# A change to a kernel

A Trainium2 kernel in raw Bass. Each change is traced through the code before it is run; then its result is given, and at the end why.

## The inputs

From the reference program:

~~~python
D_MODEL = 1024
BATCH = 1
SEQ = 1024
DEPTH = 2
ROPE_THETA = 10000.0
NORM_EPS = 1e-6
Q_BLOCK = 128
DIFF_HEADS = 4
DIFF_HEAD_DIM = 64
DIFF_QK_WIDTH = DIFF_HEADS * 2 * DIFF_HEAD_DIM
DIFF_WIDTH = DIFF_HEADS * 2 * DIFF_HEAD_DIM
DIFF_SUBLN_EPS = 1e-5
MLA_HEADS = 4
MLA_NOPE_DIM = 64
MLA_ROPE_DIM = 32
MLA_V_DIM = 64
MLA_Q_RANK = 256
MLA_KV_RANK = 128
MLA_WIDTH = MLA_HEADS * MLA_V_DIM
RET_HEADS = 4
RET_QK_DIM = 64
RET_V_DIM = 64
RET_CHUNK = 128
RET_QK_WIDTH = RET_HEADS * RET_QK_DIM
RET_WIDTH = RET_HEADS * RET_V_DIM
RET_GN_EPS = 1e-6
MIX_WIDTH = DIFF_WIDTH + MLA_WIDTH + RET_WIDTH
IN_SIZES = (DIFF_QK_WIDTH, DIFF_QK_WIDTH, DIFF_WIDTH,
            MLA_Q_RANK, MLA_KV_RANK, MLA_ROPE_DIM,
            RET_QK_WIDTH, RET_QK_WIDTH, RET_WIDTH, RET_WIDTH)
IN_COLS = sum(IN_SIZES)
FFN_HIDDEN = -(-8 * D_MODEL // (3 * 256)) * 256
kernel_name = "hybrid_diff_mla_retention_block"
_drawn_inputs = setup_inputs
def setup_inputs(seed: int = 0) -> dict:
    key = jax.random.key(seed)
    ks = jax.random.split(key, 24)
    f32 = jnp.float32
    L = DEPTH
    def dense(k, shape, fan_in):
        return jax.random.normal(k, shape, f32) * (fan_in ** -0.5)
    def gain(k, shape):
        return 1.0 + 0.01 * jax.random.normal(k, shape, f32)
    x = jax.random.normal(ks[0], (BATCH, SEQ, D_MODEL), f32)
    positions = (jnp.arange(SEQ, dtype=jnp.int32)[None, :]
                 + jax.random.randint(ks[1], (BATCH, 1), 0, 1024, dtype=jnp.int32))
    return {
        "x": x,
        "positions": positions,
        "attn_norm": gain(ks[2], (L, D_MODEL)),
        "w_in": dense(ks[3], (L, D_MODEL, IN_COLS), D_MODEL),
        "diff_lam_q1": 0.1 * jax.random.normal(ks[4], (L, DIFF_HEAD_DIM), f32),
        "diff_lam_k1": 0.1 * jax.random.normal(ks[5], (L, DIFF_HEAD_DIM), f32),
        "diff_lam_q2": 0.1 * jax.random.normal(ks[6], (L, DIFF_HEAD_DIM), f32),
        "diff_lam_k2": 0.1 * jax.random.normal(ks[7], (L, DIFF_HEAD_DIM), f32),
        "diff_subln": gain(ks[8], (L, 2 * DIFF_HEAD_DIM)),
        "mla_q_norm": gain(ks[9], (L, MLA_Q_RANK)),
        "mla_w_uq": dense(ks[10], (L, MLA_Q_RANK, MLA_HEADS * (MLA_NOPE_DIM + MLA_ROPE_DIM)), MLA_Q_RANK),
        "mla_kv_norm": gain(ks[11], (L, MLA_KV_RANK)),
        "mla_w_ukv": dense(ks[12], (L, MLA_KV_RANK, MLA_HEADS * (MLA_NOPE_DIM + MLA_V_DIM)), MLA_KV_RANK),
        "ret_gn_w": gain(ks[13], (L, RET_WIDTH)),
        "ret_gn_b": 0.01 * jax.random.normal(ks[14], (L, RET_WIDTH), f32),
        "w_out": dense(ks[15], (L, MIX_WIDTH, D_MODEL), MIX_WIDTH),
        "ffn_norm": gain(ks[16], (L, D_MODEL)),
        "w_gate": dense(ks[17], (L, D_MODEL, FFN_HIDDEN), D_MODEL),
        "w_up": dense(ks[18], (L, D_MODEL, FFN_HIDDEN), D_MODEL),
        "w_down": dense(ks[19], (L, FFN_HIDDEN, D_MODEL), FFN_HIDDEN),
        "final_norm": gain(ks[20], (D_MODEL,)),
    }
def setup_inputs(seed=0):
    import zlib
    import numpy as np
    out = dict(_drawn_inputs(seed))
    spreads = {}
    factors = {'attn_norm': 3.706,
     'diff_subln': 7.842,
     'mla_q_norm': 8.0,
     'mla_kv_norm': 8.0,
     'ret_gn_w': 8.0,
     'ret_gn_b': 8.0,
     'ffn_norm': 6.233,
     'final_norm': 5.914}
    for name, (base, spread) in spreads.items():
        noise = np.random.default_rng([zlib.crc32(name.encode()), seed]).standard_normal(out[name].shape)
        drawn = base * np.exp(spread * noise) if base else spread * noise
        out[name] = jnp.asarray(drawn.astype(out[name].dtype))
    for name, factor in factors.items():
        out[name] = (out[name] * factor).astype(out[name].dtype)
    return out
~~~

## The kernel

This version passes the check below. Parts that the changes do not touch are left out, as marked.

~~~python
import math
from contextlib import ExitStack
import numpy as np
import concourse.bass as bass
from concourse import mybir
F32 = mybir.dt.float32
F32R = mybir.dt.float32r
I32 = mybir.dt.int32
ALU = mybir.AluOpType
ACT = mybir.ActivationFunctionType
AX_X = mybir.AxisListType.X
P = 128
DEPTH = 2
SEQ = 1024
D = 1024
T = SEQ // P
KD = D // P
DESC = range(T - 1, -1, -1)
DIFF_HEADS, DIFF_DIM = 4, 64
MLA_HEADS, NOPE, ROPE, MLA_V = 4, 64, 32, 64
MLA_QK = NOPE + ROPE
# ... lines 22 to 26 left out
PAIRS = HALF // P
KH = KD // 2
DIFF_W = DIFF_HEADS * 2 * DIFF_DIM
RET_W = RET_HEADS * RET_DIM
COL_DQ, COL_DK, COL_DV = 0, DIFF_W, 2 * DIFF_W
# ... lines 32 to 40 left out
CH_DIFF, CH_MLA, CH_UKV, CH_RET, CH_OUT, CHUNKS = 0, 4, 5, 6, 8, 10
# ... lines 42 to 47 left out
NORM2_RINGS = 2 * KD + 2
RING = 2 * KD + 4 * (T + PT_RINGS) + (T + 4 * (2 * T + PT_RINGS)) + 2 * T + 2 * KD + NORM2_RINGS
# ... lines 50 to 72 stand in the diff
    for a in range(MLA_HEADS * T + 3):
        if 0 <= a - 1 < MLA_HEADS * T:
            ring += groups_of_four(T - 1 - (a - 1) % T)
        if 0 <= a - 3 < MLA_HEADS * T:
            ring += 1
            back[a - 3] = ring
        if a + T < MLA_HEADS * T:
            ring += 1
# ... lines 81 to 87 stand in the diff
    s_exp=2 * DIFF_HEADS * T + MLA_HEADS * T,
    inv_sum=ATT_UNITS, lam_ratio=DIFF_HEADS * T, p_ready=DIFF_HEADS * T, pv_done=ATT_UNITS, o_free=ATT_UNITS,
# ... lines 90 to 92 left out
    m_qrope=T, m_cn=T,
# ... lines 94 to 106 left out
SUM_CREDIT, STEP_CREDIT, X_CREDIT = 1, 1, T
# ... lines 108 to 112 left out
DN_STEPS = 7 * PAIRS
# ... lines 114 to 142 left out
def hybrid_block_kernel(nc, x, positions, attn_norm, w_in, diff_lam_q1, diff_lam_k1, diff_lam_q2, diff_lam_k2,
# ... lines 144 to 153 left out
    HT, WSLOT, XREG, EREG, MREG, CREG = 0, 64 * KB, 128 * KB, 160 * KB, 176 * KB, 200 * KB
    def sb(name, shape, dt, at):
        return nc.alloc_sbuf_tensor_at(name, shape, dt, offset=base + at)
# ... lines 157 to 163 left out
    w_diff = [weight(f"w_diff{i}", [P, KD, 3 * P], slots[i]) for i in range(2)]
# ... lines 165 to 197 left out
    m_q = sb("m_q", [P, T, MLA_HEADS, MLA_QK], F32, MREG)
    m_k = sb("m_k", [P, T, MLA_HEADS, MLA_QK], F32, MREG + 12 * KB)
    m_z = sb("m_z", [P, T, MLA_COLS], F32, slots[1] + 16 * KB)
    ct_hi = [sb(f"ct_hi{i}", [P, 3, P], F32R, slots[1] + (12, 29)[i] * KB) for i in range(2)]
# ... lines 202 to 209 stand in the diff
    gn_b = sb("gn_b", [P, RET_W], F32, HT + 63 * KB)
    rt_hi = [sb(f"rt_hi{i}", [P, 2, P], F32R, HT + (56 + i) * KB) for i in range(3)]
    rt_lo = [sb(f"rt_lo{i}", [P, 2, P], F32R, HT + (59 + i) * KB) for i in range(3)]
    rk_hi = [sb(f"rk_hi{i}", [P, P], F32R, EREG + 10 * KB + 512 * i) for i in range(2)]
    rk_lo = [sb(f"rk_lo{i}", [P, P], F32R, EREG + 11 * KB + 512 * i) for i in range(2)]
# ... lines 215 to 283 left out
    cos_m = keep("cos_m", [P, T, 16])
    sin_m = keep("sin_m", [P, T, 2, 16])
# ... lines 286 to 331 left out
    with ctx:
        ctx.enter_context(nc.allow_non_contiguous_dma(reason="columns of gains and positions, a few KB"))
        banks = ctx.enter_context(nc.psum_tensor("banks", [P, 8, 512], F32))
        S = {name: ctx.enter_context(nc.semaphore(name)) for name in PER}
# ... lines 336 to 347 left out
        def tile_of(unit):
            return T - 1 - unit % T
        DIFF_UNITS = DIFF_HEADS * T
# ... lines 351 to 369 left out
        def _(sp):
# ... lines 371 to 380 left out
            for L in range(DEPTH):
                def arrives(dst, src, name):
                    sp.dma_start(dst, src).then_inc(S[name], 16)
# ... lines 384 to 389 left out
                def load_columns(chunk, w, starts, width):
                    src = w_in[L].rearrange("(k p) n -> p k n", p=P)
                    for i, start in enumerate(starts):
                        arrives(w[:, :, i * width:(i + 1) * width], src[:, :, start:start + width],
                                f"w_in{slot(chunk)}")
                def load_diff(h):
                    load_columns(h, w_diff[h % 2][2], [c + h * P for c in (COL_DQ, COL_DK, COL_DV)], P)
                def load_ret(p):
                    load_columns(CH_RET + p, w_ret[2], [COL_RET + i * RET_W + p * P for i in range(4)], P)
# ... lines 399 to 406 stand in the diff
                    sp.wait_ge(S["x_done"], L * PER["x_done"] + done)
                    arrives(x_dram.rearrange("(t p) d -> p t d", p=P)[:, tiles, :], X[:, tiles, :], f"x_saved{half}")
# ... lines 409 to 523 left out
                for i in range(A_RING, DN_STEPS):
# ... lines 525 to 528 left out
                    load_a(i)
                    if i in rest:
# ... lines 531 to 536 stand in the diff
            sp.wait_ge(S["gu"], DEPTH * PER["gu"])
            sp.wait_ge(S["a_out"], DEPTH * PER["a_out"])
            sp.dma_start(final_gain[:], final_norm.partition_broadcast(P)).then_inc(S["final_in"], 16)
            for i, t in enumerate(NORM_TILES):
# ... lines 541 to 548 left out
        def _(pe):
# ... lines 550 to 560 left out
            def first_half(layer):
                pe.wait_ge(S["n_xn"], layer * PER["n_xn"] + T // 2)
# ... lines 563 to 569 left out
            for L in range(DEPTH):
                ring, freed = [KD], [0]
                def ring_empty():
                    if ring[0] > freed[0]:
                        pe.wait_ge(S["tr_free"], L * PER["tr_free"] + ring[0])
                    freed[0] = ring[0]
# ... lines 576 to 588 left out
                def project(u, t, chunk, w, n, parts=(0, 1)):
                    if 0 in parts:
                        pe.wait_ge(S["w_hi"], L * PER["w_hi"] + PARTS * (chunk + 1))
# ... lines 592 to 598 stand in the diff
                            pe.wait_ge(S["z_free"], L * PER["z_free"] + u - 1)
                    bank = banks[:, z_bank(u), 0:n]
                    for part in parts:
                        pairs = [pair for k in range(part * KD // 2, (part + 1) * KD // 2) for pair in
                                 split((ht_hi[:, k, tokens(t)], ht_lo[:, k, tokens(t)]), (w[0][:, k, :], w[1][:, k, :]))]
                        mm = products(bank, pairs, first=part == 0, last=part == 1)
# ... lines 605 to 613 stand in the diff
                        tr.then_inc(S["tr_done"], 1)
                def diff_project(u, part):
                    if 0 <= u < DIFF_UNITS:
                        project(u, tile_of(u), u // T, w_diff[u // T % 2], 3 * P, (part,))
# ... lines 618 to 678 left out
                def mla_up(u):
                    pe.wait_ge(S["w_hi"], L * PER["w_hi"] + CH_UKV + 1)
                    pe.wait_ge(S["w_lo"], L * PER["w_lo"] + CH_UKV)
# ... lines 682 to 690 left out
                    products(banks[:, 2 * (u % 2), 0:MLA_HEADS * MLA_QK], pairs)
                    products(banks[:, 2 * (u % 2) + 1, :], split((hi[:, 2, :], lo[:, 2, :]), (w_ukv[0][:], w_ukv[1][:])))\
                        .then_inc(S["u_done"], 1)
                for a in DIFF_STEPS:
# ... lines 695 to 700 stand in the diff
                    if a == DIFF_UNITS:
# ... lines 702 to 711 stand in the diff
                        pe.wait_ge(S["z_free"], L * PER["z_free"] + min(DIFF_UNITS, a + T - 1))
# ... lines 713 to 715 left out
                def mla_transpose(u):
                    h, t = u // T, tile_of(u)
                    if h == 0:
                        pe.wait_ge(S["m_qrope"], L * PER["m_qrope"] + u + 1)
# ... lines 720 to 983 left out
        def _(act):
# ... lines 985 to 990 left out
            act.activation(cos_m[:], cosarg[:, :, 32:48], ACT.Sin).then_inc(S["tab_act"], 1)
# ... lines 992 to 999 left out
            def high_first(layer):
                act.wait_ge(S["params_in"], layer * PER["params_in"] + PER["params_in"])
# ... lines 1002 to 1005 left out
            def weights_first(layer):
                act.wait_ge(S["w_in0"], layer * PER["w_in0"] + 16 * 3)
                for i in range(PARTS):
                    k = slice(i * KD // PARTS, (i + 1) * KD // PARTS)
                    act.activation(w_diff[0][0][:, k, :], w_diff[0][2][:, k, :], ACT.Copy).then_inc(S["w_hi"], 1)
# ... lines 1011 to 1014 left out
            for L in range(DEPTH):
                ring = [KD]
                def round_ring():
                    ring[0] += 1
                    act.wait_ge(S["tr_done"], L * PER["tr_done"] + ring[0])
                    return ring[0] - 1
                def round_weights(chunk, n_in, parts, whole=PARTS):
                    act.wait_ge(S[f"w_in{slot(chunk)}"], L * PER[f"w_in{slot(chunk)}"] + n_in)
                    for hi, raw in parts:
                        act.activation(hi, raw, ACT.Copy).then_inc(S["w_hi"], PARTS // whole)
                def square_rows(norm, i, t, ready, n):
                    act.wait_ge(S[ready], L * PER[ready] + n)
                    if norm * T + i:
                        act.wait_ge(S["n_sq"], L * PER["n_sq"] + norm * T + i)
# ... lines 1029 to 1035 left out
                def weights(chunk, parts=range(PARTS)):
# ... lines 1037 to 1040 left out
                    elif chunk == CH_UKV:
                        act.wait_ge(S["w_gain"], L * PER["w_gain"] + 1)
# ... lines 1043 to 1047 left out
                    step = KD // PARTS
                    round_weights(chunk, 16 * n, [(w[0][:, i * step:(i + 1) * step, :], w[2][:, i * step:(i + 1) * step, :])
                                                  for i in parts])
# ... lines 1051 to 1058 stand in the diff
                def diff_v(u):
                    if Z_MLA <= u < Z_MLA + T:
# ... lines 1061 to 1112 left out
                def mla_up(u):
# ... lines 1114 to 1120 left out
                    act.activation(m_v[:, t, :, 0, :], kvb[:, :, NOPE:], ACT.Copy).then_inc(S["m_vhi"], 1)
                    act.activation(m_q[:, t, :, 0:NOPE], qb[:, :, 0:NOPE], ACT.Copy)
                    act.activation(m_k[:, u, :, 0:NOPE], kvb[:, :, 0:NOPE], ACT.Copy).then_inc(S["m_nope"], 1)
                act.wait_ge(S["x_saved1"], L * PER["x_saved1"] + 16)
                for a in DIFF_STEPS:
# ... lines 1126 to 1128 left out
                    if 0 <= a - 1 < DIFF_UNITS:
                        high_probs(a - 1, tile_of(a - 1))
                    if DIFF_UNITS - 1 <= a <= DIFF_UNITS:
# ... lines 1132 to 1146 stand in the diff
                    if a == DIFF_UNITS:
                        mla_up(0)
# ... lines 1149 to 1349 left out
                act.wait_ge(S["u_c"], L * PER["u_c"] + PER["u_c"])
# ... lines 1351 to 1357 stand in the diff
                        for j in range(4):
                            act.activation(d_s1[:, j, :], banks[:, j, :], ACT.Copy).then_inc(S["d_s1"], 1)
                if L + 1 < DEPTH:
# ... lines 1361 to 1363 left out
            for i, t in enumerate(NORM_TILES):
                act.wait_ge(S["x_done"], (DEPTH - 1) * PER["x_done"] + X_CREDIT + i + 1)
# ... lines 1366 to 1373 left out
        def _(dve):
            dve.sem_inc(S["x_done"], X_CREDIT)
            dve.sem_inc(S["db_sum"], SUM_CREDIT)
# ... lines 1377 to 1392 left out
            for bits in (5, 13, 30, 50):
                part = round(left * 2.0 ** bits) / 2.0 ** bits
# ... lines 1395 to 1401 left out
            def scale_first(layer, half):
                dve.wait_ge(S["n_rstd"], layer * PER["n_rstd"] + (1 if half else 2))
                for j in range(4):
                    t = 4 * half + j
                    dve.tensor_scalar((rows if half else rows1)[:, j, :], X[:, t, :], row_rstd[:, t:t + 1], None, ALU.mult)\
                        .then_inc(S["n_xn"], 1)
            def low_first(layer, blocks):
                for k in blocks:
                    dve.wait_ge(S["tr_hi"], layer * PER["tr_hi"] + k + 1)
                    at_ = tokens(4, 4)
# ... lines 1412 to 1418 stand in the diff
                w.then_inc(S["w_lo0"], 1)
            dve.wait_ge(S["params_in"], PER["params_in"])
            scale_first(0, 1)
# ... lines 1422 to 1425 left out
            for L in range(DEPTH):
                ring, high = [KD], [KD]
# ... lines 1428 to 1432 left out
                def scale_rows(tiles, roots, halves=(rows, rows1)):
                    for t in tiles:
                        dve.wait_ge(S["n_rstd"], L * PER["n_rstd"] + roots)
                        dve.tensor_scalar(halves[t // 4][:, t % 4, :], X[:, t, :], row_rstd[:, t:t + 1], None, ALU.mult)\
                            .then_inc(S["n_xn"], 1)
# ... lines 1438 to 1448 left out
                for m in range(2):
                    if m:
                        dve.wait_ge(S["lam"], L * PER["lam"] + 1)
                    dve.tensor_tensor_reduce(lam_prod[:], lam_vec[:, 2 * m, :], lam_vec[:, 2 * m + 1, :], 1.0, 0.0, ALU.mult,
                                             ALU.add, lam_sum[:, m:m + 1]).then_inc(S["lam"], 1)
                def lambdas():
                    dve.wait_ge(S["lam"], L * PER["lam"] + 3)
                    dve.tensor_tensor(neg_lam[:], lam_exp[:, 1:2], lam_exp[:, 0:1], ALU.subtract).then_inc(S["lam"], 1)
                    dve.wait_ge(S["lam"], L * PER["lam"] + 4)
# ... lines 1458 to 1465 stand in the diff
                                                 ht_hi[:, k, at_].bitcast(F32), ALU.mult, ALU.subtract).then_inc(S["tr_free"], 1)
                def rotate(z, a, b, t):
                    dve.tensor_tensor(a[:].rearrange("p v s d -> p (v s) d"), z.rearrange("p (v d) -> p v d", d=32),
                                      cos_d[:, t, :].unsqueeze(1).to_broadcast([P, 8, 32]), ALU.mult)
                    return dve.tensor_tensor(b[:], z.rearrange("p (v s d) -> p v s d", v=4, s=2)[:, :, ::-1, :],
                                             sin_d[:, t].unsqueeze(1).to_broadcast([P, 4, 2, 32]), ALU.mult)
                def diff_rotate(u):
# ... lines 1473 to 1478 left out
                    rotate(bank[:, 0:2 * P], rope_a[u % 2], rope_b[u % 2], tile_of(u)).then_inc(S["rope_ab"], 1)
# ... lines 1480 to 1521 left out
                def take_output(dst, bank, width):
                    dve.tensor_reduce(dst, bank[:, 0:2 * width].rearrange("p (c d) -> p d c", c=2), AX_X, ALU.add).then_inc(S["o_free"], 1)
# ... lines 1524 to 1527 left out
                def mla_latents(half):
                    units = slice(4 * half, 4 * half + 4)
                    tiles = slice(4 - 4 * half, T - 4 * half)
                    dve.wait_ge(S["m_rstd"], L * PER["m_rstd"] + half + 1)
                    for u in range(T)[units]:
                        dve.tensor_scalar(m_z[:, u, 0:Q_RANK], m_z[:, u, 0:Q_RANK], m_rs[:, 0, u:u + 1], None, ALU.mult)
                        dve.tensor_scalar(m_z[:, u, Q_RANK:Q_RANK + KV_RANK], m_z[:, u, Q_RANK:Q_RANK + KV_RANK], m_rs[:, 1, u:u + 1],
                                          None, ALU.mult).then_inc(S["m_cn"], 1)
                    zr = m_z[:, units, Q_RANK + KV_RANK:MLA_COLS].rearrange("p u (s d) -> p u s d", s=2)
                    dve.tensor_tensor(mk_a[:, units], zr, cos_m[:, tiles, :][:, ::-1, :].unsqueeze(2).to_broadcast([P, 4, 2, 16]), ALU.mult)
                    dve.tensor_tensor(mk_b[:, units], zr[:, :, ::-1, :], sin_m[:, tiles][:, ::-1], ALU.mult).then_inc(S["m_kab"], 1)
# ... lines 1539 to 1542 left out
                for a in DIFF_STEPS:
# ... lines 1544 to 1549 left out
                        diff_maxima(a)
                    if 0 <= a - 1 < DIFF_UNITS:
# ... lines 1552 to 1563 stand in the diff
                        diff_maxima(a)
                    if 0 <= a < DIFF_UNITS:
                        combine(a)
                    if a == DIFF_UNITS - 2:
                        mla_latents(0)
                def mla_up(u):
                    t = tile_of(u)
                    dve.wait_ge(S["m_nope"], L * PER["m_nope"] + u + 1)
# ... lines 1572 to 1581 stand in the diff
                    t = tile_of(u)
                    r = low_ring()
# ... lines 1584 to 1598 left out
                def mla_back(a):
                    if 0 <= a < MLA_UNITS:
                        ring[0] += 1
                        dve.wait_ge(S["tr_done"], L * PER["tr_done"] + ring[0])
                        dve.wait_ge(S["o_out"], L * PER["o_out"] + DIFF_UNITS + a - 1)
# ... lines 1604 to 1613 stand in the diff
                        mla_low(u - 4)
# ... lines 1615 to 1631 left out
                def ret_inner(n):
# ... lines 1633 to 1638 left out
                    dve.tensor_tensor(r_at[:].rearrange("p (j n) -> p j n", j=2), banks[:, 0:2, 0:P], causal[:].unsqueeze(1).to_broadcast([P, 2, P]), ALU.mult).then_inc(S["r_at"], 1)
# ... lines 1640 to 1650 left out
                def ret_take(n):
# ... lines 1652 to 1655 left out
                    dve.tensor_reduce(r_sum[m % 3][:, i], banks[:, RET_OUT[0]:RET_OUT[1] + 1, 0:P].rearrange("p j (c d) -> p j d c", c=2),
                                      AX_X, ALU.add).then_inc(S["r_take"], 1)
# ... lines 1658 to 1717 left out
                def gu_sums(m, g, has_before):
# ... lines 1719 to 1722 left out
                    done = L * PER["f_sum"] + g * 8 + 4 * m
# ... lines 1724 to 1789 left out
                def gate_up(g, has_before, has_next):
                    for m in range(2):
# ... lines 1792 to 1799 left out
                        dve.tensor_tensor(u2[m][:], u1[m][:], b[1], ALU.add).then_inc(S["u_s2"], 1)
# ... lines 1801 to 1806 left out
                        dve.tensor_tensor(u3[m][:], u1[m][:], b[1], ALU.add).then_inc(S["u_s3"], 1)
# ... lines 1808 to 1815 left out
                        dve.tensor_tensor(u1[m][:], u3[m][:], b[2], ALU.add).then_inc(S["u_u1"], 1)
# ... lines 1817 to 1827 left out
                        dve.tensor_tensor(u2[m][:], u2[m][:], b[2], ALU.add).then_inc(S["u_c"], 1)
                def activation_sums(g):
                    after("a_1", g, 1, 1)
                    after("a_0", g, 1, 1)
                    done = L * PER["a_sum"] + g * 4
                    dve.tensor_tensor(as3[:], a0[0][:], a1[0][:], ALU.subtract).then_inc(S["a_sum"], 1)
                    dve.tensor_tensor(a1[0][:], a1[0][:], a1[1][:], ALU.add).then_inc(S["a_sum"], 1)
                    dve.wait_ge(S["a_sum"], done + 2)
                    dve.tensor_tensor(as2[:], a1[0][:], a0[0][:], ALU.subtract).then_inc(S["a_sum"], 1)
                    dve.wait_ge(S["a_sum"], done + 3)
# ... lines 1838 to 1845 left out
                def sums_down(i):
# ... lines 1847 to 1849 left out
                    done = L * PER["db_sum"] + dn_sums(i) + SUM_CREDIT
                    if p == 6:
# ... lines 1852 to 1854 left out
                        dve.tensor_tensor(wd11[:, k, :], wd(WD12, k), wd11[:, k, :], ALU.subtract).then_inc(S["db_sum"], 1)
                        dve.wait_ge(S["db_sum"], done - 1)
                        dve.tensor_tensor(raw, wd(WD22, k), wd11[:, k, :], ALU.subtract).then_inc(S["db_sum"], 1)
                    elif p == 7:
                        dve.tensor_tensor(raw, wd(WD22, k), wd(WD12, k), ALU.subtract).then_inc(S["db_sum"], 1)
                    elif p == 4:
                        dve.tensor_tensor(raw, wd(WD22, k), wd11[:, k, :], ALU.subtract).then_inc(S["db_sum"], 1)
                        dve.wait_ge(S["db_sum"], done - 1)
                        dve.tensor_tensor(raw, raw, wd(WD21, k), ALU.subtract).then_inc(S["db_sum"], 1)
                def take_down(p):
# ... lines 1865 to 1868 left out
                    for j in range(4):
                        left, right = slice(0, 512), slice(512, D)
                        if p == 6:
                            dve.wait_ge(S["d_s1"], L * PER["d_s1"] + 4)
                            dve.tensor_tensor(d_s2[:, j, :], d_s1[:, j, :], banks[:, 4 + j, :], ALU.add).then_inc(S["d_s2"], 1)
                        elif p == 2:
                            dve.tensor_tensor(X[:, j, left], X[:, j, left], banks[:, j, :], ALU.add).then_inc(S["d_x11"], 1)
                        elif p == 7:
                            dve.tensor_tensor(d_s1[:, j, :], d_s1[:, j, :], banks[:, 4 + j, :], ALU.add).then_inc(S["d_s3"], 1)
                        elif p == 5:
                            dve.wait_ge(S["d_x2"], L * PER["d_x2"] + 8)
                            dve.tensor_tensor(X[:, 4 + j, right], X[:, 4 + j, right], banks[:, j, :], ALU.add).then_inc(S["d_x22"], 1)
# ... lines 1881 to 1883 left out
                        elif p == 3:
                            dve.wait_ge(S["d_x12"], L * PER["d_x12"] + 4)
                            dve.wait_ge(S["d_x11"], L * PER["d_x11"] + 4)
                            dve.tensor_tensor(X[:, j, right], X[:, j, right], banks[:, j, :], ALU.add).then_inc(S["x_done"], 1)
# ... lines 1888 to 1901 stand in the diff
            for i, t in enumerate(NORM_TILES):
# ... lines 1903 to 1908 left out
        def _(pool):
            pool.memset(minus_half, -0.5).then_inc(S["half_ok"], 1)
            pool.wait_ge(S["half_ok"], 1)
# ... lines 1912 to 1919 stand in the diff
                        if norm:
                            pool.wait_ge(S["n_xn"], L * PER["n_xn"] + T)
                        pool.wait_ge(S["n_sq"], L * PER["n_sq"] + squared)
                        pool.sem_inc(S["passed"], 1)
                        pool.tensor_scalar(row_ms[:, cols], row_ss[:, cols], 1.0 / D, NORM_EPS, ALU.mult, ALU.add).then_inc(S["n_ms"], 1)
                        pool.wait_ge(S["n_ms"], L * PER["n_ms"] + done + i + 1)
                        inverse_root(row_rstd[:, cols], row_ms[:, cols]).then_inc(S["n_rstd"], 1)
                def weights(chunk, parts=range(PARTS)):
                    if chunk == CH_UKV:
                        pool.wait_ge(S["w_hi"], L * PER["w_hi"] + PARTS * (chunk + 1))
                        pool.tensor_tensor(w_uq[1][:], w_uq[2][:], w_uq[0][:].bitcast(F32), ALU.subtract)
                        pool.tensor_tensor(w_ukv[1][:], w_ukv[2][:], w_ukv[0][:].bitcast(F32), ALU.subtract).then_inc(S["w_lo"], 1)
# ... lines 1932 to 1934 left out
                    step = KD // PARTS
                    for i in parts:
                        pool.wait_ge(S["w_hi"], L * PER["w_hi"] + PARTS * chunk + i + 1)
                        k = slice(i * step, (i + 1) * step)
# ... lines 1939 to 1945 stand in the diff
                    return pool.tensor_tensor(dst[:] if copies > 1 else dst[:].unsqueeze(2), a, b, ALU.add)
# ... lines 1947 to 1952 left out
                def diff_root(a):
# ... lines 1954 to 1958 left out
                    pool.tensor_scalar(o_ms[:, b], o_ss[:, b], 1.0 / (2 * DIFF_DIM), SUBLN_EPS, ALU.mult, ALU.add).then_inc(S["o_ms"], 1)
# ... lines 1960 to 1966 left out
                    pool.tensor_tensor(d_mx[a % 2][:], d_sum[a % 2][:], o_rr[:, b].to_broadcast([P, P]), ALU.mult).then_inc(S["o_rr"], 1)
                    pool.wait_ge(S["o_rr"], L * PER["o_rr"] + a + 1)
                    pool.tensor_tensor(d_mx[a % 2][:], d_mx[a % 2][:], subln[:], ALU.mult).then_inc(S["o_out"], 1)
                def mla_roots(half):
# ... lines 1971 to 1974 left out
                    pool.tensor_scalar(m_msq[:, 1, units], m_ss[:, 1, units], 1.0 / KV_RANK, NORM_EPS, ALU.mult, ALU.add).then_inc(S["m_ms"], 1)
# ... lines 1976 to 1978 left out
                def mla_k_rotation(units, kab):
                    n = units.stop - units.start
                    pool.wait_ge(S["m_kab"], L * PER["m_kab"] + kab)
                    a, b = (x[:, units].rearrange("p u s d -> p u (s d)").unsqueeze(2).to_broadcast([P, n, MLA_HEADS, ROPE]) for x in (mk_a, mk_b))
                    pool.tensor_tensor(m_k[:, units, :, NOPE:], a, b, ALU.add).then_inc(S["m_krope"], 1)
# ... lines 1984 to 1997 stand in the diff
                    if a == DIFF_UNITS - 1:
                        mla_k_rotation(slice(0, 2), 1)
                    if a < DIFF_UNITS and a // T + 2 < CH_UKV and 3 <= a % T < 3 + PARTS:
                        weights(a // T + 2, [a % T - 3])
                    elif a == (CH_UKV - 2) * T + 1:
                        pool.wait_ge(S["w_in1"], L * PER["w_in1"] + 16 * 10)
# ... lines 2004 to 2006 left out
                        pool.tensor_scalar(w_ukv[2][:], w_ukv[2][:], kv_gain[:], None, ALU.mult).then_inc(S["w_gain"], 1)
                    elif a == (CH_UKV - 2) * T + 3:
# ... lines 2009 to 2015 stand in the diff
                mla_k_rotation(slice(6, T), 2)
                for u in range(3, T):
                    mla_q_rotation(tile_of(u))
                for step in range(MLA_UNITS + 3):
# ... lines 2020 to 2026 left out
                    if step - 1 in ret_unit_at:
                        n = ret_unit_at[step - 1]
                        pool.wait_ge(S["rope_ab"], L * PER["rope_ab"] + ROPE_RET + n + 1)
                        pool.tensor_tensor(r_rot[n], r_ab[0][:].rearrange("p v s d -> p v (s d)"),
                                           r_ab[1][:].rearrange("p v s d -> p v (s d)"), ALU.add).then_inc(S["rope_sum"], 1)
# ... lines 2032 to 2044 left out
                def ret_root(m):
# ... lines 2046 to 2050 left out
                    pool.tensor_tensor(r_ms[:, b, :].rearrange("p (i j) -> p i j", i=2), mv[:, b, :, 1].rearrange("p (i j) -> p i j", i=2),
                                       xz[:, p, 2:4].unsqueeze(1).to_broadcast([P, 2, 2]), ALU.add).then_inc(S["r_ms"], 1)
                    pool.wait_ge(S["r_ms"], L * PER["r_ms"] + m + 1)
                    inverse_root(r_rs[:, b, :], r_ms[:, b, :]).then_inc(S["r_rstd"], 1)
                def ret_finish(m):
# ... lines 2056 to 2063 left out
                    pool.tensor_tensor(r_norm[b][:], r_norm[b][:], bias, ALU.add).then_inc(S["r_gb"], 1)
# ... lines 2065 to 2071 left out
                def out_low(k):
                    pool.wait_ge(S["w_hi"], L * PER["w_hi"] + PARTS * CH_OUT + k // 2 + 1)
                    for n in (slice(0, 256), slice(256, 512)):
                        st = pool.tensor_tensor(w_o[0][1][:, k, n], w_o[0][2][:, k, n], w_o[0][0][:, k, n].bitcast(F32), ALU.subtract)
                    if k == KD - 1:
                        st.then_inc(S["w_lo"], 1)
# ... lines 2078 to 2104 left out
                def add_down(p):
# ... lines 2106 to 2108 left out
                    for j in range(4):
                        pool.wait_ge(S[taken], L * PER[taken] + j + 1)
                        if p == 6:
                            pool.tensor_tensor(X[:, j, 512:D], X[:, j, 512:D], d_s2[:, j, :], ALU.add).then_inc(S["d_x12"], 1)
                        else:
                            for cols in (slice(0, 512), slice(512, D)):
                                pool.tensor_tensor(X[:, 4 + j, cols], X[:, 4 + j, cols], d_s1[:, j, :], ALU.add).then_inc(S["d_x2"], 1)
# ... lines 2116 to 2150 left out
~~~

## The check

Each version is built for the chip and then run in the instruction-level simulator with its race detector on. The run must end, and the outputs must be finite and agree with the reference within bounds. A version can fail by a data race, a semaphore race, a deadlock, NaN or inf, wrong values, a read of memory that it has not written, or a refusal by the build. The simulator fills memory that was never written with NaN and refuses most reads of bytes that still belong to an earlier tile.

## Change 1, to the kernel above

~~~diff
--- before.py
+++ after.py
@@ -50,23 +50,26 @@
 PARTS = 4
 V_SLOTS = T + 2
 def diff_transposes(a):
+    if a < 3 - T:
+        return [0, 1] if a == 2 - T else []
     return [u for u in (a + T - 1,) if 0 <= u < DIFF_HEADS * T]
 def mla_roped(u):
     return 1 if u < 2 else 2 if u < 6 else 3
 def mla_scaled(u):
     return u // 4 + 1
 DIFF_STEPS = range(-T, DIFF_HEADS * T + 2)
-SECOND_HALF = {1 - T: range(KD // 2), 2 - T: range(KD // 2, KD)}
-SQUARE_STEP, TRANSPOSE_STEP = 4, 2
+SECOND_HALF = {(2 - T, 0): (0, 1), (2 - T, 1): (2, 3), (3 - T, 0): (4, 5), (3 - T, 1): (6, 7)}
+SQUARE_STEP, TRANSPOSE_STEP, FIRST_WEIGHTS_STEP = 6, 2, 70
 def diff_rings():
     ring, after = KD, {}
     for a in DIFF_STEPS:
-        ring += len(SECOND_HALF.get(a, ()))
+        ring += len(SECOND_HALF.get((a, 0), ()))
         if 0 <= a - 1 < DIFF_HEADS * T:
             ring += groups_of_four(T - 1 - (a - 1) % T)
         for u in diff_transposes(a):
             ring += 1
             after[u] = ring
+        ring += len(SECOND_HALF.get((a, 1), ()))
     return after
 def mla_back_rings():
     ring, back = 2 * KD + DIFF_HEADS * (T + PT_RINGS) + 2 * T, {}
@@ -81,7 +84,7 @@
     return back
 PER = dict(
     params_in=16 * 8, ret_in=16 * 3, x_saved0=16, x_saved1=16, x_back0=16, x_back1=16, mix_in=16,
-    w_in0=16 * (3 + 3 + 1 + 4 + 4 + 1), w_in1=16 * (3 + 3 + 4 + 1), w_gain=1, w_hi=PARTS * CHUNKS, w_lo=CHUNKS - 1, w_lo0=1,
+    w_in0=16 * (3 + 3 + 1 + 4 + 4 + 1), w_in1=16 * (3 + 3 + 4 + 1), w_gain=1, w_hi=PARTS * CHUNKS, w_lo=CHUNKS - 1, w_lo0=2,
     lam=5, n_sq=2 * T, n_ms=5, n_rstd=5, n_xn=2 * T, tr_done=RING, tr_hi=RING - NORM2_RINGS - MLA_HEADS * T, tr_free=RING - 1,
     z_done=Z_UNITS, z_free=Z_UNITS, rope_ab=6 * T, rope_sum=6 * T, v_hi=6 * T,
     s_done=2 * DIFF_HEADS * T + MLA_HEADS * T, s_max=2 * DIFF_HEADS * T + MLA_HEADS * T,
@@ -202,8 +205,8 @@
     ct_lo = [sb(f"ct_lo{i}", [P, 3, P], F32R, slots[1] + (12, 29)[i] * KB + 1536) for i in range(2)]
     mk_a = sb("mk_a", [P, T, 2, 16], F32, EREG + 11 * KB)
     mk_b = sb("mk_b", [P, T, 2, 16], F32, EREG + 15 * KB)
-    mq_a = sb("mq_a", [P, MLA_HEADS, 2, 16], F32, EREG + 5120)
-    mq_b = sb("mq_b", [P, MLA_HEADS, 2, 16], F32, EREG + 5632)
+    mq_a = [sb(f"mq_a{i}", [P, MLA_HEADS, 2, 16], F32, EREG + 5120 + 1024 * i) for i in range(2)]
+    mq_b = [sb(f"mq_b{i}", [P, MLA_HEADS, 2, 16], F32, EREG + 5632 + 1024 * i) for i in range(2)]
     m_square = sb("m_square", [P, Q_RANK], F32, MREG + 21 * KB)
     causal = sb("causal", [P, P], F32, slots[1] + 11 * KB + 512)
     gn_w = sb("gn_w", [P, RET_W], F32, HT + 62 * KB)
@@ -399,8 +402,9 @@
                 def load_out(c):
                     arrives(w_o[c][2][:], w_out[L].rearrange("(k p) n -> p k n", p=P)[:, :, c * 512:(c + 1) * 512],
                             f"w_in{c}")
-                sp.wait_ge(S["db_sum"], L * PER["db_sum"] + SUM_CREDIT)
-                load_diff(0)
+                if not L:
+                    sp.wait_ge(S["db_sum"], L * PER["db_sum"] + SUM_CREDIT)
+                    load_diff(0)
                 def save_x(half, done):
                     tiles = slice(4 * half, 4 * half + 4)
                     sp.wait_ge(S[f"x_in{half}"], 16)
@@ -531,6 +535,11 @@
                         load_wd(*rest[i])
                     if i == 13:
                         load_wd(WD21, "wd21", 1, 0)
+                    if i == FIRST_WEIGHTS_STEP and L + 1 < DEPTH:
+                        sp.wait_ge(S["db_sum"], (L + 1) * PER["db_sum"] + SUM_CREDIT)
+                        for j, c in enumerate((COL_DQ, COL_DK, COL_DV)):
+                            arrives(w_diff[0][2][:, :, j * P:(j + 1) * P], w_in[L + 1].rearrange("(k p) n -> p k n", p=P)[:, :, c:c + P],
+                                    "w_in0")
                     if 14 <= i < 14 + T:
                         t = i - 14
                         arrives(X[:, t, :], x_dram.rearrange("(t p) d -> t p d", p=P)[t], "x_again")
@@ -592,7 +601,7 @@
                         if chunk:
                             pe.wait_ge(S["w_lo"], L * PER["w_lo"] + chunk)
                         else:
-                            pe.wait_ge(S["w_lo0"], L * PER["w_lo0"] + 1)
+                            pe.wait_ge(S["w_lo0"], L * PER["w_lo0"] + PER["w_lo0"])
                         if u > T:
                             pe.wait_ge(S["z_free"], L * PER["z_free"] + u)
                         elif u >= 2:
@@ -605,9 +614,9 @@
                     if 1 in parts:
                         mm.then_inc(S["z_done"], 1)
                 ring_empty()
-                def second_half(blocks):
-                    pe.wait_ge(S["n_xn"], L * PER["n_xn"] + T)
-                    for k in blocks:
+                def second_half(a, part):
+                    for k in SECOND_HALF.get((a, part), ()):
+                        pe.wait_ge(S["n_xn"], L * PER["n_xn"] + T)
                         bank = take_ring()
                         for j in range(4):
                             tr = pe.transpose(bank[:, tokens(j)], rows1[:, j, tokens(k)], ident[:])
@@ -695,6 +704,7 @@
                     if 0 <= a < DIFF_UNITS and a % T:
                         diff_scores(a)
                     diff_project(a + T, 0)
+                    second_half(a, 0)
                     diff_probs(a - 1)
                     if a >= DIFF_UNITS - 1 and a - DIFF_UNITS < 1:
                         mla_transpose_latents(a - DIFF_UNITS + 1)
@@ -702,10 +712,9 @@
                         mla_up(0)
                     if a % T:
                         diff_project(a + T, 1)
-                    if a in SECOND_HALF:
-                        second_half(SECOND_HALF[a])
                     for u in diff_transposes(a):
                         diff_transpose(u)
+                    second_half(a, 1)
                     if a % T == 0:
                         diff_project(a + T, 1)
                     if a >= T:
@@ -1051,8 +1060,8 @@
                 if L:
                     for i in range(T // 2, T):
                         square_first(L, i)
-                def high_second(blocks):
-                    for k in blocks:
+                def high_second(a, part):
+                    for k in SECOND_HALF.get((a, part), ()):
                         r = round_ring()
                         act.activation(ht_hi[:, k, tokens(0, 4)], banks[:, TR_BANKS[r % 2], :], ACT.Copy,
                                        scale=attn_gain[:, k:k + 1]).then_inc(S["tr_hi"], 1)
@@ -1132,15 +1141,15 @@
                         mla_high(a - DIFF_UNITS + 1)
                     if a == DIFF_UNITS:
                         mla_squares(T - 1)
+                    high_second(a, 0)
                     if a % T:
                         diff_exponentials(a)
                         diff_v(a + T)
-                    if a in SECOND_HALF:
-                        high_second(SECOND_HALF[a])
-                    if a == 1 - T:
+                    if a == 2 - T:
                         act.wait_ge(S["x_saved0"], L * PER["x_saved0"] + 16)
                     for u in diff_transposes(a):
                         diff_qk(u)
+                    high_second(a, 1)
                     if a % T == 0:
                         diff_v(a + T)
                     diff_square(a - 2)
@@ -1351,7 +1360,7 @@
                 act.activation(u2[1][:], u2[1][:], ACT.Silu).then_inc(S["u_g1"], 1)
                 for i in range(DN_EARLY, DN_STEPS):
                     down_high(i)
-                    if L + 1 < DEPTH and i >= DN_STEPS - SQUARE_STEP:
+                    if L + 1 < DEPTH and 0 <= i - DN_STEPS + SQUARE_STEP < T // 2:
                         square_first(L + 1, i - DN_STEPS + SQUARE_STEP)
                     if i == PAIRS + B_RING - 1:
                         act.wait_ge(S["d_step"], L * PER["d_step"] + (PAIRS + STEP_CREDIT))
@@ -1412,7 +1421,7 @@
                     dve.scalar_tensor_tensor(ht_lo[:, k, at_], banks[:, NORM_BANKS[k % 4], :], attn_gain[:, k:k + 1],
                                              ht_hi[:, k, at_].bitcast(F32), ALU.mult, ALU.subtract).then_inc(S["tr_free"], 1)
             def weights_first(layer):
-                for i in range(PARTS):
+                for i in range(PARTS // 2):
                     k = slice(i * KD // PARTS, (i + 1) * KD // PARTS)
                     dve.wait_ge(S["w_hi"], layer * PER["w_hi"] + i + 1)
                     w = dve.tensor_tensor(w_diff[0][1][:, k, :], w_diff[0][2][:, k, :], w_diff[0][0][:, k, :].bitcast(F32), ALU.subtract)
@@ -1458,8 +1467,8 @@
                     dve.tensor_tensor(neg_lam[:], neg_lam[:], lam_const[:, 0:1], ALU.subtract)
                     dve.tensor_scalar(subln[:], subln[:], lam_const[:, 1:2], None, ALU.mult).then_inc(S["lam"], 1)
                     dve.wait_ge(S["lam"], L * PER["lam"] + 5)
-                def low_second(blocks):
-                    for k in blocks:
+                def low_second(a, part):
+                    for k in SECOND_HALF.get((a, part), ()):
                         r = low_ring()
                         at_ = tokens(0, 4)
                         dve.scalar_tensor_tensor(ht_lo[:, k, at_], banks[:, TR_BANKS[r % 2], :], attn_gain[:, k:k + 1],
@@ -1552,12 +1561,12 @@
                         low_probs(tile_of(a - 1))
                     if DIFF_UNITS - 1 <= a <= DIFF_UNITS:
                         mla_low_latents(a - DIFF_UNITS + 1)
+                    low_second(a, 0)
                     if a % T:
                         diff_rotate(a + T)
-                    if a in SECOND_HALF:
-                        low_second(SECOND_HALF[a])
                     for u in diff_transposes(a):
                         diff_low(u)
+                    low_second(a, 1)
                     if a % T == 0:
                         diff_rotate(a + T)
                     if a % T == 0:
@@ -1572,10 +1581,10 @@
                     qb = banks[:, 2 * (u % 2), 0:MLA_HEADS * MLA_QK].rearrange("p (h d) -> p h d", h=MLA_HEADS)
                     kvb = banks[:, 2 * (u % 2) + 1, :].rearrange("p (h d) -> p h d", h=MLA_HEADS)
                     qr = qb[:, :, NOPE:].rearrange("p h (s d) -> p h s d", s=2)
-                    if u >= 1:
-                        dve.wait_ge(S["m_qrope"], L * PER["m_qrope"] + u)
-                    dve.tensor_tensor(mq_a[:], qr, cos_m[:, t, :].unsqueeze(1).unsqueeze(1).to_broadcast([P, MLA_HEADS, 2, 16]), ALU.mult)
-                    dve.tensor_tensor(mq_b[:], qr[:, :, ::-1, :], sin_m[:, t].unsqueeze(1).to_broadcast([P, MLA_HEADS, 2, 16]),
+                    if u >= 2:
+                        dve.wait_ge(S["m_qrope"], L * PER["m_qrope"] + u - 1)
+                    dve.tensor_tensor(mq_a[u % 2][:], qr, cos_m[:, t, :].unsqueeze(1).unsqueeze(1).to_broadcast([P, MLA_HEADS, 2, 16]), ALU.mult)
+                    dve.tensor_tensor(mq_b[u % 2][:], qr[:, :, ::-1, :], sin_m[:, t].unsqueeze(1).to_broadcast([P, MLA_HEADS, 2, 16]),
                                       ALU.mult).then_inc(S["m_qab"], 1)
                     dve.tensor_tensor(m_v[:, t, :, 1, :], kvb[:, :, NOPE:], m_v[:, t, :, 0, :].bitcast(F32), ALU.subtract).then_inc(S["u_free"], 1)
                 def mla_low(u):
@@ -1604,10 +1613,11 @@
                         dve.tensor_reduce(m_sum[a % 2][:], banks[:, TR_BANKS[(ring[0] - 1) % 2], 0:P].rearrange("p (c d) -> p d c", c=2), AX_X, ALU.add)\
                             .then_inc(S["tr_free"], 1)
                 mla_up(0)
-                mla_latents(1)
                 for u in range(3, T + 4):
                     if u <= T:
                         mla_low_latents(u - 1)
+                    if u == 4:
+                        mla_latents(1)
                     if u < T + 2:
                         mla_up(u - 2)
                     if u >= 4:
@@ -1888,14 +1898,15 @@
                 for i in range(DN_EARLY, DN_STEPS):
                     if i + 1 < DN_STEPS:
                         sums_down(i + 1)
+                    if i == DN_STEPS - 1 and L + 1 < DEPTH:
+                        scale_first(L + 1, 1)
                     down_low(i)
                     e = i - B_RING + 1
                     if e > 0 and e % PAIRS == 0 and e // PAIRS > 1:
                         take_down(DN_ORDER[e // PAIRS - 1])
                 if L + 1 < DEPTH:
+                    dve.wait_ge(S["params_in"], (L + 2) * PER["params_in"])
                     weights_first(L + 1)
-                    dve.wait_ge(S["params_in"], (L + 2) * PER["params_in"])
-                    scale_first(L + 1, 1)
                     low_first(L + 1, range(KD))
                 take_down(3)
             dve.wait_ge(S["final_in"], 16)
@@ -1912,8 +1923,8 @@
             def inverse_root(out_, in_):
                 return pool.tensor_tensor(out_, in_, minus_half[:, 0:in_.shape[1]], ALU.pow)
             for L in range(DEPTH):
-                def inverse_roots(norm, groups, done):
-                    squared = norm * T
+                def inverse_roots(norm, groups, done, squared=0):
+                    squared += norm * T
                     for i, (start, end) in enumerate(groups):
                         cols = slice(start, end)
                         squared += end - start
@@ -1939,7 +1950,21 @@
                         st = pool.tensor_tensor(w[1][:, k, :], w[2][:, k, :], w[0][:, k, :].bitcast(F32), ALU.subtract)
                         if i == PARTS - 1:
                             st.then_inc(S["w_lo"], 1)
-                inverse_roots(0, [(4, T), (0, 4)], 0)
+                inverse_roots(0, [(4, T)], 0)
+                for i in range(PARTS // 2, PARTS):
+                    k = slice(i * KD // PARTS, (i + 1) * KD // PARTS)
+                    if L:
+                        pool.wait_ge(S["w_hi"], L * PER["w_hi"] + i + 1)
+                        w = pool.tensor_tensor(w_diff[0][1][:, k, :], w_diff[0][2][:, k, :], w_diff[0][0][:, k, :].bitcast(F32), ALU.subtract)
+                if L:
+                    w.then_inc(S["w_lo0"], 1)
+                inverse_roots(0, [(0, 4)], 1, 4)
+                if not L:
+                    for i in range(PARTS // 2, PARTS):
+                        k = slice(i * KD // PARTS, (i + 1) * KD // PARTS)
+                        pool.wait_ge(S["w_hi"], i + 1)
+                        w = pool.tensor_tensor(w_diff[0][1][:, k, :], w_diff[0][2][:, k, :], w_diff[0][0][:, k, :].bitcast(F32), ALU.subtract)
+                    w.then_inc(S["w_lo0"], 1)
                 def rotation(n, a, b, dst, copies):
                     pool.wait_ge(S["rope_ab"], L * PER["rope_ab"] + n + 1)
                     a, b = (x[:].rearrange("p v s d -> p v (s d)").unsqueeze(2).to_broadcast([P, 4, copies, 64]) for x in (a, b))
@@ -1984,14 +2009,14 @@
                 def mla_q_rotation(t):
                     u = T - 1 - t
                     pool.wait_ge(S["m_qab"], L * PER["m_qab"] + u + 1)
-                    pool.tensor_tensor(m_q[:, t, :, NOPE:], mq_a[:].rearrange("p h s d -> p h (s d)"), mq_b[:].rearrange("p h s d -> p h (s d)"),
-                                       ALU.add).then_inc(S["m_qrope"], 1)
+                    pool.tensor_tensor(m_q[:, t, :, NOPE:], mq_a[u % 2][:].rearrange("p h s d -> p h (s d)"),
+                                       mq_b[u % 2][:].rearrange("p h s d -> p h (s d)"), ALU.add).then_inc(S["m_qrope"], 1)
                 for a in DIFF_STEPS:
                     diff_rotation(a + T)
                     if a == DIFF_UNITS:
                         mla_roots(1)
-                    if a == DIFF_UNITS + 1:
                         mla_q_rotation(tile_of(0))
+                        mla_q_rotation(tile_of(1))
                     diff_root(a - 2)
                     if a == DIFF_UNITS - 3:
                         mla_roots(0)
@@ -2009,7 +2034,6 @@
                         weights(CH_UKV)
                 pool.wait_ge(S["pv_done"], L * PER["pv_done"] + DIFF_UNITS)
                 mla_k_rotation(slice(2, 6), 2)
-                mla_q_rotation(tile_of(1))
                 mla_q_rotation(tile_of(2))
                 pool.wait_ge(S["mix_out0"], L * PER["mix_out0"] + 16 * DIFF_HEADS * T // 2)
                 pool.wait_ge(S["mix_out1"], L * PER["mix_out1"] + 16 * DIFF_HEADS * T // 2)
~~~

### Trace

1. Hunks, in order.
- `diff_transposes`: steps below 3-T give [], except 2-T, which gives [0, 1]. `SECOND_HALF` becomes (2-T,0):(0,1), (2-T,1):(2,3), (3-T,0):(4,5), (3-T,1):(6,7). `SQUARE_STEP` is 6; `diff_rings` is recounted.
- `w_lo0` per layer goes from 1 to 2.
- `mq_a`, `mq_b` become pairs in EREG.
- SP loads layer 1's first weights at down step 70 instead of at the layer's start.
- PE waits `w_lo0` for the full count; `second_half(a, part)` stands before `diff_probs` and after the transposes.
- ACT and DVE place `high_second` and `low_second` alike; the `x_saved0` wait moves to 2-T.
- ACT squares four tiles from step DN_STEPS-6.
- DVE `weights_first` covers parts 0 and 1; `mla_up` waits `m_qrope` at u-1; `mla_latents(1)` moves to u == 4; `scale_first` moves before the last `down_low`.
- Pool splits `inverse_roots`, takes weight parts 2 and 3, and issues q rotations 0 and 1 at a == DIFF_UNITS.

2. Do the three engines and `diff_rings` agree on the transpose ring? At a=-6, PE issues b0,b1, then u0,u1, then b2,b3. At a=-5 it issues b4,b5, u2, b6,b7. ACT runs `high_second(a, 0)`, `diff_qk`, `high_second(a, 1)`; DVE runs `low_second(a, 0)`, `diff_low`, `low_second(a, 1)`. `diff_rings` adds the parts on both sides of the transposes. `groups_of_four` counts only for a >= 1, so the order is the same everywhere, eight blocks in all.

3. Is `w_lo0` countable? Layer 0: DVE gives one after part 1, and Pool one after `inverse_roots(0, [(0, 4)], 1, 4)`. PE waits for 2; in layer 1 for 4. Each wait needs both engines' increments, so neither can stand in for the other.

4. Do the split roots count right? First call: squared = 4, `n_ms` reaches 1. Second: squared starts at 4, ends at 8, `n_ms` wait is 0+1+0+1 = 2. These equal the old pair's numbers. In layer 1 Pool waits for `w_hi` 40+3 and 40+4 after publishing the first root that DVE's `scale_first(L + 1, 1)` needs, so the printed lines show no cycle there.

5. Does the second half of the normalised input still arrive before PE uses it? The writes are ACT `ht_hi[:, k, tokens(0, 4)]` and DVE `ht_lo[:, k, at_]` with `at_ = tokens(0, 4)`, which publishes `tr_free`. The first reader is the unit with tile 3: `tile_of(4)` = 8-1-4 = 3, projected at a = -4 by `diff_project(a + T, ...)`. Tile 3 lies inside tokens(0, 4).

Part 0 reads k = 0..3, part 1 reads k = 4..7. Since -4 % 8 = 4 is nonzero, part 1 is issued before the transposes of that step.

6. What PE waits for between block 7's transpose and that read, by hand:
- a=-5, last action: `second_half(a, 1)` takes ring places for b6 and b7. `take_ring` is left out; `TR_BANKS[r % 2]` has two banks. Even a strict form, waiting before b7's own transpose, cannot wait for b7's evacuation.
- a=-5 afterwards: `a % T == 0` is false (3), and `a >= T` is false.
- a=-4: `diff_scores` is skipped because a < 0. `diff_project(4, 0)` waits `w_hi` for 4, `w_lo0` for its 2, and, as u is not above T, `z_free` for u-1 = 3.
- `second_half(-4, 0)`: no key. `diff_probs(-5)`: no unit by the guard used throughout for a-1. The latent branch needs a >= 31.
- `diff_project(4, 1)`: `if 0 in parts` is false, so no wait at all. It reads `ht_hi[:, 4..7, tokens(3)]` and `ht_lo` likewise.

7. Could `z_free` 3 imply the evacuation of b7? It means units 0, 1 and 2 are released. Unit 2 is handled at a=-6, in `diff_rotate(2)` on DVE and `diff_v(2)` on ACT. Blocks 6 and 7 are rounded at a=-5 in part 1, behind even unit 3's rotation. The handling of unit 2 therefore precedes the `ht_hi`/`ht_lo` writes for k = 6 and 7 in both queues. It orders nothing for them.

8. Could another wait carry it? `w_hi` and `w_lo0` for chunk 0 were already satisfied at unit 0, before b6 was issued. Transpose u2 stands before b6. Transpose u3 would take the next ring place, but comes after part 1 of unit 4. The program order PE transposes then PE matmuls orders only PE's own work; the rounding happens on ACT and DVE. The architecture page of the Trainium skill says engines run in parallel and synchronise only through semaphores.

9. How was it closed before? Blocks 4..7 ran at a=-6, followed by transposes u1 (a=-6) and u2 (a=-5). With two banks, the take for u2 needs b7's bank to be free, so `tr_free` had covered b7 before a=-4. The new order puts b6 and b7 last and loses both following takes. For k = 0..3, b5's take needs b3's bank, so part 0 stays ordered; only the tail of part 1 is exposed.

10. Remaining places. `mq` pair: unit u >= 2 waits `m_qrope` for u-1, meaning unit u-2 has been added, so the two-slot reuse is ordered. Bytes: 5120..6144 and 6144..7168 of EREG; neighbours there are partly left out. Pool's rotations 0 and 1 at a == DIFF_UNITS wait `m_qab` 1 and 2; DVE runs `mla_up(0)` after its step loop and `mla_up(1)` at u == 3. Pool's remaining work at that step, `mla_roots(1)` and `diff_root(a - 2)`, has left-out lines, so no cycle is claimed.

11. SP's early load waits for `db_sum` of the whole layer, but no longer passes the ring waits of `load_a` for steps 71 to 76. The overlap of `w_diff[0][2]` with down-phase buffers is left out, so it stays undecided. DN_STEPS = 77 with PAIRS = 11, and step 70 is reached. `w_in0` still gets three arrivals.

12. Weighing: the certain finding is the missing order between ACT/DVE writing `ht_hi`/`ht_lo` for k = 6 and 7, tiles 0..3, and PE reading tile 3 in part 1 of unit 4. It arises first in layer 0. The bytes may happen to land in time, but no wait on the printed path enforces it, so the race detector should report it whatever the values are. The left-out places come behind it. The forecast is a data race in SBUF.

Verdict before the run: it fails with a data race (chance of passing: 8 in 100).

### Result

The version failed with a data race.

~~~text
RaceCondition: Single-core race (core 0)
READ(ht_hi_49) without proper synchronization with prior op WRITE(ht_hi_49) which is Activation instruction #43, but this READ is only synchronized with Activation instructions through #42.
Prior Instruction I-14066 : ACT Activation wait:S[tr_done]>=18 out=[dt.float32r@ht_hi_49_set+6144:[[8192, 128], [1, 512]]] in=[dt.float32@banks_set+3072:[[4096, 128], [1, 512]], 0, dt.float32@stats_303_set+18:[[208, 128], [1, 1]], 0] func=ActivationFunctionType.Copy  update:S[tr_hi]++1
Current Instruction I-1641 :  PE Matmult out=[dt.float32@banks_set+2048:[[4096, 128], [1, 384]]] in=[dt.float32r@w_diff0_hi_51_set+2304:[[3072, 128], [1, 384]], dt.float32r@ht_hi_49_set+6528:[[8192, 128], [1, 128]]] start_tensor_calc=False stop_tensor_calc=False tile_size=(128, 128) tile_position=(0, 0) 
~~~

## Trying a fix

Step 6, with steps 7 to 9, already found this fault. Activation #43, `tr_done` >= 18, writes block 6 at +6144; the matmul at +6528 reads k = 6, tile 3. A repair must make PE wait for blocks 6 and 7 before part 1 of unit 4; `ring_empty()` does.

~~~diff
--- before.py
+++ after.py
@@ -711,4 +711,6 @@
                     if a == DIFF_UNITS:
                         mla_up(0)
+                    if a == 4 - T:
+                        ring_empty()
                     if a % T:
                         diff_project(a + T, 1)
~~~

At a = -4 the ring count is 8 + 8 + 3 = 19, so PE waits for `tr_free` 19, which DVE gives only after block 7's low part, itself behind the high part. Part 0 stays covered by the takes of blocks 4 and 5. DVE's path to 19 needs only units 0 to 3 and issued transposes, so no cycle appears. The first race may have hidden faults in the early weight load, the `mq` bytes or layer 1, whose lines are partly left out. Chance of passing: 75 in 100.

The patched version passed the check.

The passing run confirms that the added wait orders the reads; it was not run on a chip. This cures the fault: PE waits between the two parts of unit 4, before its first reads of blocks 6 and 7. The wait stands before all of part 1, so it also holds back the products for k = 4 and 5, which the takes of blocks 6 and 7 would cover already; "before part 1 of unit 4" is thus stricter than the repair needs, and a wait just before the products for k = 6 would do. "DVE's path to 19 needs only units 0 to 3 and issued transposes" is too narrow: ACT's rounding also waits for `x_saved0`. The cover of part 0 rests on the left-out `take_ring`. The printed lines show no other place to mend.

## Why change 1 failed

The rule comes from the code and the Trainium skill's architecture page: engines are ordered only by semaphores, so the last ring blocks need a wait between their rounding and their reader. Before the change, block 7 was place 17, and the take for u2 at place 19, a step before the reader, likely waited for its bank. A chip is exposed to stale operands; no run shows how often they would be read.

The trace in hindsight. Steps 6 to 9 decided it, and they hold. Step 9 relied on the left-out `take_ring`; the message's synchronisation ending one instruction before block 6's write fits it. The `ht_lo` half of the finding is not named by the message, but the same wait covers it. The patched version retains the early load of step 11 and the `mq` pair of step 10, so the check reports no fault in either; the layout lines behind them remain left out.

To carry over. When ring work is moved behind its last following take, check that the reader of its results still has a wait covering the final blocks, because a take in a two-bank ring implicitly orders only the places at least two back.
